# Gated two-branch attention block followed by a routed sixteen-expert feed-forward layer

A Trainium2 kernel in Tile, and a series of changes to it. Each change is traced through the code, then its result is given.

The kernel computes a softmax branch and a stick-breaking branch of attention, gates and projects them, normalises the result and routes 512 tokens to 16 experts. The expert loop runs eight steps `c` per expert `e`; the down projection for expert `e - 1`, with the accumulating `scatter` into `x1d` for experts up to 13, stands at step `AHEAD = 4` of expert `e`, and expert 15's down projection follows the loop. Experts from `SMALL = 10` on use 64 token slots, and `general` handles tokens beyond capacity in a runtime loop under `tc.If`. The last normalisation takes most rows from `base`, then overwrites the rows of experts 12 to 15 through `again` and `scatter_out`. While `ordered[0]` is set, instructions passed through `ko` keep program order on their engine, and tracked accesses to tiles and DRAM give the semaphores between engines and DMA queues.

## The kernel

This version passes the check below. Parts that the changes do not touch are left out, as marked.

~~~python
from contextlib import ExitStack
import concourse.bass as bass
import concourse.tile as tile
from concourse import mybir
from concourse._compat import with_exitstack
F32 = mybir.dt.float32
F32R = mybir.dt.float32r
BF = mybir.dt.bfloat16
I32 = mybir.dt.int32
AF = mybir.ActivationFunctionType
OP = mybir.AluOpType
AX = mybir.AxisListType
P = 128
S = 512
D = 1024
KT = D // P
NT = S // P
HD = 64
NE = 16
DE = 512
CAP = 128
NS = 3
NR = NE - NS
SMALL = 10
TWICE = NE - 3, NE - 1
FINAL = NE - 3
HS = 64
ALPHA = 2.0 ** 0.25
EPS = 1e-5
SCALE = HD ** -0.5
NEG = -1.0e30
BIG = 16384
TINY = 2.0 ** -126
NG = 8
NRAW = 24
GB = 1
NRAW3 = 11
AHEAD = 4
LOADC = 2, 0
GENERAL = 12, 3
SPX = 1
PLAIN0 = 4
RAW1 = 2
EARLY = 2
RING = 4
NXG = 2
LASTP = 180
WARM = 8
# ... lines 49 to 52 left out
def kernel_body(ctx: ExitStack, tc: tile.TileContext, xT, x, wq, wv, relr, wupa, wupb, wout,
                      ln1g, ln1b, wrt, brt, gbc, wg, wu, wd, ln2g, ln2b, out):
    nc = tc.nc
    PSUM = bass.MemoryType.PSUM
    def sb(name, bufs=1, side="left"):
        return tc.tile_pool(name=name, bufs=bufs, side=side, reuse_waits="tile")
    def ps(name):
        return tc.tile_pool(name=name, bufs=1, space=PSUM, reuse_waits="tile")
    const = ctx.enter_context(sb("const"))
    ring = ctx.enter_context(sb("ring"))
    dram = ctx.enter_context(tc.tile_pool(name="dram", bufs=1, space=bass.MemoryType.DRAM))
    ctx.enter_context(nc.allow_non_contiguous_dma(reason="row layouts"))
    x1d = dram.tile([S, D], F32, name="x1d")
    x1k = dram.tile([S, D], F32, name="x1k")
    jp = const.tile([P, P], I32, name="jp")
    nc.gpsimd.iota(jp, pattern=[[1, P]], base=0, channel_multiplier=-1)
    ident = const.tile([P, P], F32, name="ident")
    nc.vector.tensor_scalar(ident, jp, 0.0, None, op0=OP.is_equal)
    identb = const.tile([P, P], BF, name="identb")
    nc.vector.tensor_scalar(identb, jp, 0.0, None, op0=OP.is_equal)
    tri = const.tile([P, P], BF, name="tri")
    nc.vector.tensor_scalar(tri, jp, 0.0, None, op0=OP.is_gt)
    mhalf = const.tile([P, 1], F32, name="mhalf")
    nc.gpsimd.memset(mhalf, -0.5)
    ones = const.tile([P, P], BF, name="ones")
    nc.gpsimd.memset(ones, 1.0)
    slots = const.tile([P, P], F32, name="slots")
    nc.gpsimd.iota(slots, pattern=[[1, P]], base=1, channel_multiplier=0,
                   allow_small_or_imprecise_dtypes=True)
    c4 = const.tile([P, 4], F32, name="c4")
    nc.gpsimd.iota(c4, pattern=[[-1, 4]], base=4, channel_multiplier=0, allow_small_or_imprecise_dtypes=True)
    tie = const.tile([P, 4, 4], F32, name="tie")
    nc.gpsimd.iota(tie, pattern=[[-1, 4], [1, 4]], base=0, channel_multiplier=0, allow_small_or_imprecise_dtypes=True)
    nc.vector.tensor_scalar(tie, tie, 0.0, -TINY, op0=OP.is_lt, op1=OP.mult)
    tokf = const.tile([P, NT, NE], F32, name="tokf")
    nc.gpsimd.iota(tokf, pattern=[[P, NT], [0, NE]], base=BIG, channel_multiplier=1,
                   allow_small_or_imprecise_dtypes=True)
    part = const.tile([P, 1], BF, name="part")
    nc.gpsimd.iota(part, pattern=[[0, 1]], base=0, channel_multiplier=1, allow_small_or_imprecise_dtypes=True)
    aux = const.tile([P, NT], BF, name="aux")
    nc.gpsimd.iota(aux, pattern=[[P, NT]], base=-BIG, channel_multiplier=0,
                   allow_small_or_imprecise_dtypes=True)
    ordered, pe_order = [False], [False]
    def ko(ins):
        pe = pe_order[0] and ins.ins.engine == mybir.EngineType.PE
        return tc.keep_in_program_order(ins) if ordered[0] or pe else ins
    def split_hi(raw, eng="a"):
        hi = ring.tile([P, 1024], F32R, name="whi", bufs=RING)
        lo = ring.tile([P, 1024], F32R, name="wlo", bufs=RING)
        if eng == "a":
            ko(nc.scalar.activation(hi, raw, AF.Copy))
        else:
            ko(nc.vector.tensor_copy(hi, raw))
        return raw, hi, lo
    def split_lo(raw, hi, lo, eng="v"):
        e = nc.vector if eng == "v" else nc.gpsimd
        ko(e.tensor_tensor(lo, raw, hi.bitcast(F32), op=OP.subtract))
        return hi, lo
    def split(raw, eng="a", leng="v"):
        return split_lo(*split_hi(raw, eng), leng)
    def split_w(src):
        raw = raw1.tile([P, 1024], F32, name="raw", bufs=RAW1)
        nc.sync.dma_start(raw, src)
        return split(raw)
    def busy(o, n):
        for _ in range(n):
            ko(nc.tensor.matmul(o.rearrange("p (k f) -> p k f", k=4), ones, ones[:, None, :].to_broadcast([P, 4, P]),
                                start=True, stop=True))
    def mm3(o, ahi, alo, bhi, blo, start, stop):
        ko(nc.tensor.matmul(o, ahi, bhi, start=start, stop=False))
        ko(nc.tensor.matmul(o, ahi, blo, start=False, stop=False))
        ko(nc.tensor.matmul(o, alo, bhi, start=False, stop=stop))
# ... lines 125 to 135 left out
    sbmask = at.tile([P, P], BF, name="sbmask")
    nc.vector.tensor_scalar(sbmask, jp, 0.0, NEG, op0=OP.is_ge, op1=OP.mult)
    xhi = xpool.tile([P, KT, S], F32R, name="xhi")
    xlo = xpool.tile([P, KT, S], F32R, name="xlo")
    VT = []
    OH = [opool.tile([P, 4, S], F32R, name=f"ohi{b}") for b in range(2)]
    OL = [opool.tile([P, 4, S], F32R, name=f"olo{b}") for b in range(2)]
    def load_x(c, first):
        raw = at.tile([P, 1024], F32, name="xr", bufs=2)
        if c == 0:
            w = raw1.tile([P, 1024], F32, name="raw", bufs=RAW1)
            hi = ring.tile([P, 1024], F32R, name="whi", bufs=RING)
            lo = ring.tile([P, 1024], F32R, name="wlo", bufs=RING)
# ... lines 149 to 165 left out
    def values(b):
        VT.append(at.tile([P, NT, 512], F32, name=f"v{b}"))
        acc = [aps.tile([P, 512], F32, name="s" if i < 2 else "tp", bufs=2) for i in range(NT)]
# ... lines 169 to 179 left out
    def project(col, done, psum=None):
        st = {}
        def step(kt):
            if kt == 0:
                st["w"] = split_w(wq[col])
                st["o"] = psum() if psum else aps.tile([P, S], F32, name="pj", bufs=3)
            hi, lo = st["w"]
            cs = slice(kt * P, (kt + 1) * P)
            mm3(st["o"], hi[:, cs], lo[:, cs], xhi[:, kt], xlo[:, kt], kt == 0, kt == KT - 1)
            if kt == KT - 1:
                done(st["o"])
        return [lambda kt=kt: step(kt) for kt in range(KT)]
    def qk_proj(b, pr):
        heads = [[], []]
        sgn = -SCALE if b == 0 else SCALE
        def q_done(pq):
            for h in range(2):
                hs = slice(h * HD, (h + 1) * HD)
                q = at.tile([P, S], F32R, name="q", bufs=4)
                nc.scalar.activation(q[0:HD], pq[hs], AF.Copy, scale=sgn)
                nc.vector.scalar_tensor_tensor(q[HD:P], pq[hs], sgn, q[0:HD].bitcast(F32),
                                               op0=OP.mult, op1=OP.subtract)
                heads[h].append(q)
        def k_done(pk):
            for h in range(2):
                hs = slice(h * HD, (h + 1) * HD)
                k1 = at.tile([P, S], F32R, name="k1", bufs=4)
                k2 = at.tile([P, S], F32R, name="k2", bufs=4)
# ... lines 208 to 214 left out
    def scores(hd, i, mask):
# ... lines 216 to 218 left out
        s = aps.tile([P, S], F32, name="s", bufs=2)
# ... lines 220 to 225 left out
    class Head:
        def __init__(self, b, pr, h, hd):
            self.b, self.h, self.head, self.hd = b, h, 2 * pr + h, hd
            self.p, self.off = [], 0
        def S(self, i):
            (self.softmax if self.b == 0 else self.sticks)(i)
        def softmax(self, i):
            if i == 0:
                self.tb = at.tile([P, S], F32, name="bt", bufs=2)
# ... lines 235 to 237 left out
                self.st = at.tile([P, 3, NT], F32, name="st", bufs=2)
# ... lines 239 to 241 left out
            l = at.tile([P, S - P * (1 - i % 2)], F32, name=f"l{i % 2}")
            nc.vector.tensor_tensor_reduce(l[:, :n], s[:, :n], self.tb[:, S - n:], scale=1.0, scalar=-NEG,
                                           op0=OP.add, op1=OP.min, accum_out=st[:, 0, i:i + 1])
            p = at.tile([P, n], F32, name=f"p{i}", bufs=2 if i else 1)
# ... lines 246 to 250 left out
        def sticks(self, i):
            n = (i + 1) * P
            s = scores(self.hd, i, True)
            kp = at.tile([P, S - P * (1 - i % 2)], F32, name=f"l{i % 2}")
            nc.scalar.activation(kp[:, :n], s[:, :n], AF.Sigmoid, scale=-1.0)
            bt = at.tile([P, S], F32, name="bt", bufs=2)
            nc.scalar.activation(bt[:, :n], s[:, :n], AF.Sigmoid)
            g = at.tile([P, S - P * (1 - i % 2)], F32, name=f"g{i % 2}")
            nc.vector.tensor_tensor_scan(g[:, :n][:, ::-1], kp[:, :n][:, ::-1], kp[:, :n][:, ::-1],
                                         1.0, op0=OP.mult, op1=OP.bypass)
            p = at.tile([P, n], F32, name=f"p{i}", bufs=2 if i else 1)
# ... lines 262 to 264 left out
        def T(self, u):
            if u == 0:
                self.pT = at.tile([P, 1280], F32, name="pT", bufs=3)
            tp = aps.tile([P, S], F32, name="tp", bufs=2)
# ... lines 269 to 279 left out
    def gate(c, b, g, psum=None):
        def done(pg):
            if phase[0]:
                nc.scalar.activation(g, pg, AF.Sigmoid)
            else:
                nc.scalar.activation(g, pg, AF.Copy)
                logits.append(g)
        return project(24 + 8 * b + c, done, psum)
    early, queue, phase = {}, [], [0]
    for n in range(NG):
        c, b = divmod(n, 2)
        early[c, b] = gpool.tile([P, S], F32, name=f"ge{n}")
        queue += gate(c, b, early[c, b])
    def run(steps, n=KT):
        for f in steps[:n]:
            f()
        del steps[:n]
    pe_order[0] = True
    pairs = [(b, pr) for b in range(2) for pr in range(4)]
    busy(aps.tile([P, S], F32, name="pv", bufs=1), WARM)
# ... lines 300 to 305 left out
    def products(pi):
        b, pr = pairs[pi]
        pv = aps.tile([P, S], F32, name="pv", bufs=1)
        off = 0
        for j in range(NT):
            n = S - j * P
            for h in range(2):
                H = heads_[2 * pi + h]
# ... lines 314 to 320 left out
    for k in range(2 * len(pairs)):
# ... lines 322 to 326 left out
        H = Head(b, pr, k % 2, heads[k % 2])
        if k % 2 == 0:
            nxt = None
            if k // 2 + 1 < len(pairs):
                Q, K, nxt = qk_proj(*pairs[k // 2 + 1])
                F = [Q, K]
            else:
                F = [queue, queue]
# ... lines 335 to 376 left out
    xn = [raw3.tile([P, D], F32, name=f"raw{NRAW + 8 + i}") for i in range(NT)]
    lnw = x1p.tile([P, 2, D], F32, name="lnw")
    nc.scalar.dma_start(lnw[:, 0], ln1g.to_broadcast([P, D]))
    nc.scalar.dma_start(lnw[:, 1], ln1b.to_broadcast([P, D]))
    wr = mp.tile([P, KT, NE], F32, name="wr")
    nc.scalar.dma_start(wr, wrt.rearrange("(k p) e -> p k e", p=P))
    gb = mp.tile([P, 2, KT], F32, name="gb")
    nc.scalar.dma_start(gb, gbc)
    onesf = mp.tile([P, P], F32, name="onesf")
    nc.gpsimd.memset(onesf, 1.0)
    br = mp.tile([1, NE], F32, name="br")
    nc.scalar.dma_start(br, brt)
    wrb = mp.tile([P, KT, NE], F32, name="wrb")
# ... lines 390 to 393 left out
    MH, ML = ([raw3.tile([P, KT, P], F32R, name=f"raw{NRAW + 2 * i + n}") for i in range(NT)] for n in range(2))
    rsum = mp.tile([P, 2, NE], F32, name="rsum")
# ... lines 396 to 398 left out
    pgb = mps.tile([P, 2, NE], F32, name="tx")
    nc.tensor.matmul(pgb, onesf, rsum, start=True, stop=True)
    gbw = mp.tile([P, 2, NE], F32, name="gbw")
    nc.vector.tensor_copy(gbw, pgb)
    wo = []
    for c2 in range(KT // 2):
        gates = {}
        for c in (2 * c2, 2 * c2 + 1):
            for b in range(2):
                if (c, b) in early:
                    g = early[c, b]
                else:
                    g = gpool.tile([P, S], F32, name=f"ge{(2 * c + b) % NG}")
                    run(gate(c, b, g, lambda: mps.tile([P, S], F32, name="a", bufs=3)))
                gates[c, b] = g
        for b, wup in enumerate((wupa, wupb)):
            hi, lo = split_w(wup[c2])
            for c in (2 * c2, 2 * c2 + 1):
                g = gates[c, b]
                pu = mps.tile([P, S], F32, name="a", bufs=3)
# ... lines 419 to 436 left out
    for n in [0, 1, 2, 3, 20, 21, 22, 23, 4, 5, 6, 7, 8, 9, 10, 11, 12, 13, 14, 15, 16, 17, 18, 19]:
        rawp.tile([P, 1024], F32, name=f"raw{n}")
    xgb = [keep.tile([P, D], F32, name=f"xg{j}") for j in range(NXG)]
# ... lines 440 to 445 left out
    def slot(n):
        if n < nwo:
            return n
        n -= nwo
        first = lap1 + second
        return first[n] if n < len(first) else lap[(n - len(first)) % len(lap)]
    def place(n, dt=F32):
        return (rawp if n < NRAW else raw3).tile([P, 1024], dt, name=f"raw{n}")
    def big(dt=F32):
        n = slot(nbig[0])
        nbig[0] += 1
        return place(n, dt)
    def load2(src):
        raw = big()
        nc.sync.dma_start(raw, src)
        return raw
# ... lines 462 to 473 left out
    issued, known = [0], {}
    def chunk(e, src, c):
        if e < NS:
            return src[e, c]
        if e not in known:
            ins, vals = nc.values_load_multi_w_load_instructions(
                eid[0:1, e - NS:e - NS + 1], engines=(mybir.EngineType.SP,), min_val=NS, max_val=NE - 1,
                skip_runtime_bounds_check_because="the sum of NS..NE-1 times a row that holds a single one")
            ko(ins[0])
            known[e] = vals[0]
        return src[bass.ds(known[e], 1), c].rearrange("o p f -> p (o f)")
    def prefetch():
        m = issued[0]
        if m < len(stream):
            issued[0] += 1
            n = order[m]
            raw = xgb[m - 2] if 2 <= m < 4 else big()
            ko(nc.sync.dma_start(raw, chunk(*stream[n])))
            loaded[n] = raw
# ... lines 493 to 495 left out
    def next_w(hi=False):
        n = splits.pop(0)
        used.append(n)
        if hi:
            return split_hi(loaded[n])
        r = split(loaded[n])
        if n >= 4:
            prefetch()
        return r
    def next_plain():
        prefetch()
        return loaded[plain.pop(0)]
    po = [mps.tile([P, 512], F32, name="o", bufs=4) for _ in range(NT)]
# ... lines 509 to 516 left out
    stt = [mp.tile([P, 2, 6], F32, name=f"lnst{i}") for i in range(NT)]
    def residual(i, hf, po):
        hs = slice(hf * 512, (hf + 1) * 512)
        ko(nc.vector.scalar_tensor_tensor(xn[i][:, hs], xn[i][:, hs], ALPHA, po, op0=OP.mult, op1=OP.add))
        ko(nc.vector.bn_stats(stt[i][:, hf], xn[i][:, hs]))
# ... lines 522 to 526 left out
    def small(name, dt=F32):
        return mp.tile([P, NT, NE], dt, name=name)
    lofs = small("lofs")
    lg = keep.tile([P, NT, NE], F32, name="lg")
    mb = keep.tile([P, NT, NE], BF, name="mb")
    pos = keep.tile([P, NT, NE], F32, name="pos")
    vmax = keep.tile([P, NT], F32, name="vmax")
    rs = keep.tile([P, NT], F32, name="rs")
    idx = keep.tile([P, NE], I32, name="idx")
    lp = mps.tile([P, 2, NT, NE], F32, name="tx")
    mvs = []
    def bc(t, n):
        return t[:, :, None].to_broadcast([P, NT, n])
    xts = {}
    def router_t(i, hf):
        tp = mps.tile([P, 512], F32, name="a", bufs=3)
# ... lines 543 to 545 left out
        xt = xts[i, hf] = mp.tile([P, 512], F32, name=f"g{hf}", bufs=GB)
# ... lines 547 to 551 left out
    def router_m(i, hf):
        for k in range(4):
            ko(nc.tensor.matmul(lp[:, hf, i], xts[i, hf][:, k * P:(k + 1) * P], wr[:, 4 * hf + k],
                                start=k == 0, stop=k == 3))
    def norm_stats(i):
        mv = mp.tile([P, 4], F32, name="lnmv", bufs=4)
        mvs.append(mv)
        ko(nc.vector.bn_aggr(mv[:, 0:2], stt[i].rearrange("p a b -> p (a b)")))
        ko(nc.vector.tensor_scalar(mv[:, 1:2], mv[:, 1:2], EPS, None, op0=OP.add))
        ko(nc.gpsimd.tensor_tensor(rs[:, i:i + 1], mv[:, 1:2], mhalf, op=OP.pow))
    def offset_mean(i):
        ko(nc.vector.scalar_tensor_tensor(lofs[:, i], gbw[:, 0], mvs[i][:, 0:1], lp[:, 0, i],
                                          op0=OP.mult, op1=OP.subtract))
    def offsets(i):
        mv = mvs[i]
        ko(nc.vector.tensor_tensor(mv[:, 2:3], mv[:, 1:2], rs[:, i:i + 1], op=OP.mult))
        ko(nc.vector.scalar_tensor_tensor(lofs[:, i], gbw[:, 1], mv[:, 2:3], lofs[:, i],
                                          op0=OP.mult, op1=OP.subtract))
    x1s = xn
    def norm(i):
        mv = mvs[i]
        ko(nc.vector.scalar_tensor_tensor(xn[i], xn[i], mv[:, 0:1], lnw[:, 0], op0=OP.subtract, op1=OP.mult))
        ko(nc.vector.scalar_tensor_tensor(xn[i], xn[i], rs[:, i:i + 1], lnw[:, 1], op0=OP.mult, op1=OP.add))
    def store(d, i, hs=slice(0, D)):
        ko(nc.sync.dma_start(d[i * P:(i + 1) * P, hs], x1s[i][:, hs]))
    pp = mps.tile([P, NT, NE], F32, name="o", bufs=4)
    def route(i):
# ... lines 579 to 581 left out
        gm, en, og, d, c, rk = (mp.tile([P] + sh, F32, name=n) for n, sh in (
            ("gm", [4]), ("en", [4]), ("og", [4]), ("d", [4, 4, 4]), ("c", [4, 4, 4]), ("rk", [4, 4])))
        kk = mp.tile([P, 1], F32, name="kk")
# ... lines 585 to 594 left out
    def place_tokens(i):
        ko(nc.vector.scalar_tensor_tensor(pos[:, i], pp[:, i], 1.0, mb[:, i], op0=OP.add, op1=OP.mult))
    def positions(i, place=True):
        ko(nc.tensor.matmul(pp[:, i], tri, mb[:, i], start=True, stop=i == 0))
        for j in range(i):
            ko(nc.tensor.matmul(pp[:, i], ones, mb[:, j], start=False, stop=j == i - 1))
        if place:
            place_tokens(i)
    def slot_onehot(e):
        oh = (ep if e == 2 else keep).tile([P, NT, P], BF, name="hl" if e == 2 else f"oh{e % 2}")
        n = HS if e >= SMALL and e not in TWICE else P
        of = slots
        if e in TWICE:
            of = ep.tile([P, 512], F32, name="gl1")[:, :P]
# ... lines 609 to 614 left out
    def onehot_first(a, b):
        ko(nc.vector.tensor_tensor(ohf[:, a:b], slots[:, None, :].to_broadcast([P, b - a, P]),
                                   pos[:, a:b, 0:1].to_broadcast([P, b - a, P]), op=OP.is_equal))
    def slot_rows(e, oh, pi):
        for i in range(NT):
            ko(nc.tensor.matmul(pi, oh[:, i], part, start=i == 0, stop=False))
            ko(nc.tensor.matmul(pi, oh[:, i], aux[:, i:i + 1], start=False, stop=i == NT - 1))
    def slot_tables(a, b, name="th"):
        pi = eps_.tile([P, b - a, 5], F32, name=name)
        m = HS if a >= SMALL and a not in TWICE else P
        for e in range(a, b):
            oh = lateoh.pop(e)
            for i in range(NT):
                ko(nc.tensor.matmul(pi[:m, e - a], oh[:, i, :m], wp[:, i, e], start=i == 0, stop=i == NT - 1))
        rows = keep.tile([P, b - a, 1], F32, name="rows")
        ko(nc.vector.tensor_reduce(rows[:m], pi[:m, :, 3:5], axis=AX.X, op=OP.add))
        ko(nc.vector.tensor_scalar(idx[:m, a:b], rows[:m, :, 0], float(BIG), None, op0=OP.add))
        ko(nc.vector.tensor_reduce(wsl[:m, a:b], pi[:m, :, 0:3], axis=AX.X, op=OP.add))
    lateoh = {}
    p2 = {}
    def out_proj(i, a, b):
        ts = slice(i * P, (i + 1) * P)
        if a == 0:
            p2[i] = mps.tile([P, 512], F32, name="o", bufs=4)
# ... lines 639 to 647 left out
    for i in range(NT):
# ... lines 649 to 682 left out
        if i == 2:
            ohf = mp.tile([P, NT, P], F32, name="g0", bufs=GB)
# ... lines 685 to 692 left out
    xps = [mps.tile([P, 512], F32, name="o", bufs=4) for _ in range(2)]
    picks = [(i, kt) for i in range(NT) for kt in range(KT)]
    def pick(n):
        for _ in range(n):
            i, kt = picks.pop(0)
            ko(nc.tensor.matmul(xps[kt // 4][:, kt % 4 * P:(kt % 4 + 1) * P], xn[i][:, kt * P:(kt + 1) * P], ohf[:, i],
                                start=i == 0 and kt % 4 == 0, stop=i == NT - 1 and kt % 4 == 3))
# ... lines 700 to 718 left out
    pr = keep.tile([P, NT, NE], F32, name="pr")
    ko(nc.vector.tensor_tensor(pr, lg, bc(vmax, NE), op=OP.subtract))
    ko(nc.vector.tensor_tensor(pr, pr, bc(rs, NE), op=OP.mult))
    wet = keep.tile([P, NE, NT], F32, name="wet")
    wp = keep.tile([P, NT, NE, 5], BF, name="wp")
    nc.gpsimd.tensor_copy(wp[:, :, :, 3], part[:, None, :].to_broadcast([P, NT, NE]))
    nc.gpsimd.tensor_copy(wp[:, :, :, 4], bc(aux, NE))
    wsl = keep.tile([P, NE], F32, name="wsl")
    sm = keep.tile([P, NT, 1], F32, name="sm")
    def token_weights():
        wt = wet.rearrange("p e t -> p t e")
        for k, out in enumerate((pr, wt)):
            ko(nc.vector.tensor_reduce(sm, pr, axis=AX.X, op=OP.add))
            ko(nc.vector.reciprocal(sm, sm))
            ko(nc.vector.scalar_tensor_tensor(out, pr, (1.0, 1.0 / ALPHA)[k], sm.to_broadcast([P, NT, NE]),
                                              op0=OP.mult, op1=OP.mult))
            if k == 0:
                ko(nc.vector.tensor_tensor(pr, pr, mb, op=OP.mult))
    def weight_parts(rest, cs):
        for k in range(3):
            ko(nc.vector.tensor_copy(wp[:, :, cs, k], rest))
            if k < 2:
                ko(nc.vector.tensor_tensor(pr[:, :, cs], rest, wp[:, :, cs, k], op=OP.subtract))
                rest = pr[:, :, cs]
    pc = mps.tile([P, NE], F32, name="a", bufs=3)
    for i in range(NT):
        ko(nc.tensor.matmul(pc, ones, mb[:, i], start=i == 0, stop=i == NT - 1))
    cnt = keep.tile([P, NE], F32, name="cnt")
    cm = keep.tile([P, 1], F32, name="cm")
    bump = keep.tile([P, NE], F32, name="bump")
    nc.gpsimd.memset(bump, 0.0)
    eid = keep.tile([P, NR], I32, name="eid")
    pick(15)
    def gather(e):
        m = HS if e >= SMALL else P
        ko(nc.gpsimd.indirect_dma_start(
            out=xgb[e % NXG][:m], out_offset=None, in_=x1k,
            in_offset=bass.IndirectOffsetOnAxis(ap=idx[:m, e:e + 1], axis=0),
            bounds_check=S - 1, oob_is_err=False))
    xgt = {}
    xfirst = [place(NRAW + 8 + n, (F32R, F32)[n]).rearrange("p (k t) -> p k t", k=KT) for n in range(2)]
    for hf in range(2):
        xgt[0, hf] = [xfirst[hf][:, 4 * n:4 * n + 4] for n in range(2)]
    def split_first(hf, part):
        gh, gl = xgt[0, hf]
        t3_ = xps[hf].rearrange("p (k t) -> p k t", k=4)
        if hf == 1:
            ko(nc.scalar.activation(gh, t3_, AF.Copy))
        elif part == 0:
            ko(nc.scalar.activation(gh, t3_, AF.Copy))
        else:
            ko(nc.vector.tensor_tensor(gl, t3_, gh.bitcast(F32), op=OP.subtract))
    pre.append(next_w(hi=True))
    ko(nc.scalar.activation(pr, pr, AF.Exp))
    pre.append(next_w(hi=True))
    split_first(0, 0)
    pre.append(next_w(hi=True))
    split_first(1, 0)
    split_lo(*pre[1])
# ... lines 778 to 782 left out
    e_m.close()
    ep = ctx.enter_context(sb("ep"))
    eps_ = ctx.enter_context(ps("eps"))
    xtp = {}
    NN = NR * NR
    pb = ep.tile([P, 512], F32, name="gh1")[:, :NN].rearrange("p (a b) -> p a b", a=NR)
    rank = ep.tile([P, NR], F32, name="rank")
    eidf = ep.tile([P, NR], F32, name="eidf")
    posr = ep.tile([P, NT, NR], F32, name="posr")
    wer = ep.tile([P, NT, NR], F32, name="wer")
    cu = ep.tile([P, NR], F32, name="cu")
    def square():
        return ep.tile([P, D], F32, name="y")[:, :NN].rearrange("p (a b) -> p a b", a=NR)
    def ranks():
        ko(nc.vector.scalar_tensor_tensor(cu, slots[:, :NR], -1.0 / NE, cnt[:, NS:], op0=OP.mult, op1=OP.add))
        d = square()
        ko(nc.vector.tensor_tensor(d, cu[:, None, :].to_broadcast([P, NR, NR]), cu[:, :, None].to_broadcast([P, NR, NR]),
                                   op=OP.is_ge))
        ko(nc.vector.tensor_reduce(rank, d, axis=AX.X, op=OP.add))
        ko(nc.vector.tensor_tensor(pb, rank[:, None, :].to_broadcast([P, NR, NR]),
                                   slots[:, :NR, None].to_broadcast([P, NR, NR]), op=OP.is_equal))
        d = square()
        ko(nc.vector.tensor_tensor(d, pb, slots[:, None, NS - 1:NE - 1].to_broadcast([P, NR, NR]), op=OP.mult))
        ko(nc.vector.tensor_reduce(eidf, d, axis=AX.X, op=OP.add))
        ko(nc.vector.tensor_copy(eid, eidf))
    def by_rank(out, src):
        d = ep.tile([P, D], F32, name="y")[:, :NT * NN].rearrange("p (i a b) -> p i a b", i=NT, a=NR)
        ko(nc.vector.tensor_tensor(d, src[:, :, None, NS:].to_broadcast([P, NT, NR, NR]),
                                   pb[:, None].to_broadcast([P, NT, NR, NR]), op=OP.mult))
        ko(nc.vector.tensor_reduce(out, d, axis=AX.X, op=OP.add))
    def largest():
        ko(nc.vector.tensor_scalar(bump[:, NS:], rank, SMALL - NS + 0.5, float(CAP - HS), op0=OP.is_gt, op1=OP.mult))
        ko(nc.vector.tensor_tensor_reduce(cnt, cnt, bump, scale=1.0, scalar=0.0, op0=OP.add, op1=OP.max, accum_out=cm))
    def transpose_x(e, hf):
        xg = xgb[e % NXG]
        if e >= SMALL:
            if hf == 0:
                tp = xtp[e, hf] = eps_.tile([P, KT, HS], F32, name="tx")
# ... lines 821 to 823 left out
        tp = xtp[e, hf] = eps_.tile([P, 512], F32, name="tx")
# ... lines 825 to 827 left out
    def split_x(e, hf):
        if e >= SMALL:
            if hf == 0:
                xt = xgt[e] = ep.tile([P, KT, HS], F32, name=f"gh{e % 2}")
                tp = xtp.pop((e, 0))
                ko(nc.scalar.activation(xt[:, :4], tp[:, :4], AF.Copy))
                ko(nc.vector.tensor_copy(xt[:, 4:], tp[:, 4:]))
            return
        gh, gl = xgt[e, hf] = [ep.tile([P, 4, P], F32R, name=f"{n}{hf}") for n in ("gh", "gl")]
        t3_ = xtp.pop((e, hf)).rearrange("p (k t) -> p k t", k=4)
        ko(nc.scalar.activation(gh, t3_, AF.Copy))
        ko(nc.vector.tensor_tensor(gl, t3_, gh.bitcast(F32), op=OP.subtract))
    def weights():
        return pre.pop(0)[-2:]
    def ahead(**kw):
        if splits and len(pre) < RING - 1:
            pre.append(next_w(**kw))
    def down(e, hh, hl):
        py = [eps_.tile([P, 512], F32, name=f"py{j}") for j in range(2)]
        def mm(c, hf, hi, lo):
            ws = slice(hf * 512, (hf + 1) * 512)
            mm3(py[hf], hh[:, c], hl[:, c], hi[:, ws], lo[:, ws], c == 0, c == 3)
        for c in range(4):
            if e + 2 < NE and c in (0, 2):
                transpose_x(e + 2, c // 2)
                if c == 0:
# ... lines 854 to 858 left out
        y = ep.tile([P, D], F32, name="y")
        for hf in range(2):
            ko(nc.scalar.activation(y[:, hf * 512:(hf + 1) * 512], py[hf], AF.Copy))
        scatter(e, y)
    def scatter(e, y):
        m = HS if e >= SMALL else P
        ko(nc.gpsimd.indirect_dma_start(
            out=x1d, out_offset=bass.IndirectOffsetOnAxis(ap=idx[:m, e:e + 1], axis=0),
            in_=y[:m], in_offset=None, bounds_check=S - 1, oob_is_err=False, compute_op=OP.add))
    def down_small(e, ht):
        py = eps_.tile([P, 512], F32, name="pu", bufs=2)
        for c in range(4):
            if e + 2 < NE and c == 0:
                transpose_x(e + 2, 0)
                split_x(e + 2, 0)
# ... lines 874 to 879 left out
        y = ep.tile([P, D], F32, name="y")
        ko(nc.scalar.activation(y[:HS, :512], py[:HS], AF.Copy))
        ko(nc.vector.tensor_copy(y[:HS, 512:], py[HS:]))
        scatter(e, y)
    def general(most):
        def at_(n, shape=None, dt=F32):
            t = ring.tile([P, 1024], dt, name="wlo" if n in (2, 3) else "whi", bufs=RING)
            return t if shape is None else t[:, :shape[0] * shape[1]].rearrange("p (k t) -> p k t", k=shape[0])
        with tc.If(most > CAP):
            ov = at_(0)[:, :NT * NE].rearrange("p (i e) -> p i e", i=NT)
            nc.vector.tensor_tensor(ov, pos, bump[:, None].to_broadcast([P, NT, NE]), op=OP.add)
            nc.vector.tensor_scalar(ov, ov, float(CAP), -float(BIG), op0=OP.is_gt, op1=OP.mult)
            nc.vector.tensor_tensor(ov, ov, tokf, op=OP.add)
            oi = at_(1, dt=I32)[:, :NT * NE].rearrange("p (e i) -> p e i", e=NE)
            nc.vector.tensor_copy(oi.rearrange("p e t -> p t e"), ov)
            oid = dram.tile([P, NE, NT], I32, name="oid")
            nc.gpsimd.dma_start(oid, oi)
            wed = dram.tile([P, NE, NT], F32, name="wed")
            nc.gpsimd.dma_start(wed, wet)
            with tc.For_i(0, NE, 1) as ei:
                oe = ep.tile([P, 1, NT], I32, name="oe")
                nc.gpsimd.dma_start(oe, oid[:, bass.ds(ei, 1)])
                we = ep.tile([P, 1, NT], F32, name="we")
                nc.gpsimd.dma_start(we, wed[:, bass.ds(ei, 1)])
                for i in range(NT):
                    xi = at_(0)
                    nc.gpsimd.dma_start(xi, x1k[i * P:(i + 1) * P])
                    gx = at_(1, (KT, P))
                    for hf in range(2):
                        tp = eps_.tile([P, 512], F32, name="tx")
                        for k in range(4):
                            kt = 4 * hf + k
                            nc.tensor.transpose(tp[:, k * P:(k + 1) * P], xi[:, kt * P:(kt + 1) * P], ident)
                        nc.vector.tensor_copy(gx[:, 4 * hf:4 * hf + 4], tp.rearrange("p (k t) -> p k t", k=4))
                    gu = [eps_.tile([P, DE], F32, name=f"py{j}") for j in range(2)]
                    for w, src in enumerate((wg, wu)):
                        for c in range(4):
                            wt = at_(2 + c % 2, (2, DE))
                            nc.gpsimd.dma_start(wt, src[bass.ds(ei, 1), c].rearrange(
                                "o p (k f) -> p (o k) f", k=2))
                            for k in range(2):
# ... lines 921 to 925 left out
                    tp = eps_.tile([P, 512], F32, name="tx")
# ... lines 927 to 931 left out
                    for hf in range(2):
                        yp = eps_.tile([P, 512], F32, name="th")
                        for c in range(2):
                            wt = at_(2 + c % 2, (2, 512))
                            nc.gpsimd.dma_start(wt, wd[bass.ds(ei, 1), 2 * c:2 * c + 2, :,
                                                       hf * 512:(hf + 1) * 512].rearrange(
                                                           "o k p f -> p (o k) f"))
                            for k in range(2):
                                nc.tensor.matmul(yp, ht[:, 2 * c + k], wt[:, k],
                                                 start=c + k == 0, stop=c + k == 2)
                        nc.scalar.activation(y[:, hf * 512:(hf + 1) * 512], yp, AF.Copy,
                                             scale=we[:, 0, i:i + 1])
                    nc.gpsimd.indirect_dma_start(
                        out=x1d, out_offset=bass.IndirectOffsetOnAxis(ap=oe[:, 0, i:i + 1], axis=0),
                        in_=y, in_offset=None, bounds_check=S - 1, oob_is_err=False,
                        compute_op=OP.add)
    def hidden_t(h):
        tp = eps_.tile([P, 512], F32, name="th")
        for k in range(4):
            ko(nc.tensor.transpose(tp[:, k * P:(k + 1) * P], h[:, k * P:(k + 1) * P], ident))
        hh = ep.tile([P, 4, P], F32R, name="hh")
        hl = ep.tile([P, 4, P], F32R, name="hl")
        t3_ = tp.rearrange("p (k t) -> p k t", k=4)
        ko(nc.scalar.activation(hh, t3_, AF.Copy))
        ko(nc.vector.tensor_tensor(hl, t3_, hh.bitcast(F32), op=OP.subtract))
        return hh, hl
    def hidden_small(h):
        tp = eps_.tile([P, 4, HS], F32, name="th")
        for k in range(4):
            ko(nc.tensor.transpose(tp[:, k], h[:HS, k * P:(k + 1) * P], ident[:HS, :HS]))
        ht = ep.tile([P, 4, HS], F32, name="hl")
        ko(nc.scalar.activation(ht[:, :2], tp[:, :2], AF.Copy))
        ko(nc.vector.tensor_copy(ht[:, 2:], tp[:, 2:]))
        return ht
    def spare(name, dt=F32):
        return ring.tile([P, D], dt, name=name, bufs=RING)
    lnw2, base, ids, again, rstd2 = [], [], {}, {}, {}
    def final_loads():
        for src in (ln2g, ln2b):
            lnw2.append(spare("whi"))
            ko(nc.scalar.dma_start(lnw2[-1], src.to_broadcast([P, D])))
        for i in range(NT):
            base.append(spare(("whi", "wlo")[i // 2]))
            ko(nc.scalar.dma_start(base[i], x1d[i * P:(i + 1) * P]))
    def pair_rows(e):
        ids[e] = ep.tile([P, 1], I32, name="ids", bufs=2)
        ko(nc.vector.tensor_copy(ids[e][:HS], idx[:HS, e:e + 1]))
        ko(nc.vector.tensor_copy(ids[e][HS:], idx[HS:, e + 1:e + 2]))
        again[e] = big()
        ko(nc.gpsimd.indirect_dma_start(
            out=again[e], out_offset=None, in_=x1d, in_offset=bass.IndirectOffsetOnAxis(ap=ids[e], axis=0),
            bounds_check=S - 1, oob_is_err=False))
    def norm2_stats(key, halves):
        st = ep.tile([P, 2, 6], F32, name="st")
        mv = rstd2[key] = ep.tile([P, 4], F32, name="mv", bufs=2)
        for hf in range(2):
            ko(nc.vector.bn_stats(st[:, hf], halves[hf]))
        ko(nc.vector.bn_aggr(mv[:, 0:2], st.rearrange("p a b -> p (a b)")))
        ko(nc.vector.tensor_scalar(mv[:, 1:2], mv[:, 1:2], EPS / ALPHA ** 2, None, op0=OP.add))
        ko(nc.gpsimd.tensor_tensor(mv[:, 2:3], mv[:, 1:2], mhalf, op=OP.pow))
    def norm2_apply(key, o, src, ws):
        mv = rstd2[key]
        for k, (i, v, w) in enumerate(zip(src, ws, ws)):
            ko(nc.vector.scalar_tensor_tensor(o[:, v], i, mv[:, 0:1], lnw2[0][:, w], op0=OP.subtract, op1=OP.mult))
        for v in ws:
            ko(nc.vector.scalar_tensor_tensor(o[:, v], o[:, v], mv[:, 2:3], lnw2[1][:, v], op0=OP.mult, op1=OP.add))
    halves = [slice(0, 512), slice(512, D)]
    def norm2_tile(i, part):
        if part == 0:
            norm2_stats(i, [base[i][:, v] for v in halves])
        else:
            norm2_apply(i, base[i], [base[i]], [slice(0, D)])
            ko(nc.sync.dma_start(out[i * P:(i + 1) * P], base[i]))
    def scatter_out(e, o):
        ko(nc.gpsimd.indirect_dma_start(
            out=out, out_offset=bass.IndirectOffsetOnAxis(ap=ids[e], axis=0),
            in_=o, in_offset=None, bounds_check=S - 1, oob_is_err=False))
    def norm2_pair(e, part):
        if part == 0:
            norm2_stats("p", [again[e][:, v] for v in halves])
        else:
            norm2_apply("p", again[e], [again[e]], [slice(0, D)])
            scatter_out(e, again[e])
    def same_tokens(e):
        gid = ep.tile([P, 1], F32, name="gid")
        ko(nc.vector.tensor_copy(gid, ids[e]))
        diag = spare("wlo")[:, :P]
        ko(nc.vector.tensor_scalar(diag, ident, gid, None, op0=OP.mult))
        rows = eps_.tile([P, P], F32, name="py0")
        onesf = ep.tile([P, 512], F32, name="gl0")[:, :P]
        nc.gpsimd.memset(onesf, 1.0)
        ko(nc.tensor.matmul(rows, onesf, diag, start=True, stop=True))
        same = spare("wlo")[:, :P]
        ko(nc.vector.tensor_scalar(same, rows, gid, None, op0=OP.is_equal))
        return same
    pz = []
    def copy_last(e, py):
        es = slice(0, HS) if e == NE - 2 else slice(HS, P)
        ko(nc.scalar.activation(ylast[es, :512], py[:HS], AF.Copy))
        ko(nc.vector.tensor_copy(ylast[es, 512:], py[HS:]))
    def finish_hidden(e, h):
        return hidden_t(h) if e < SMALL else (hidden_small(h),)
    for e in range(NE):
        few, last = e >= SMALL, e == NE - 1
        if few:
            pgu = [eps_.tile([P, DE], F32, name="pg", bufs=2)]
        else:
            pgu = [eps_.tile([P, DE], F32, name=n, bufs=2) for n in ("pg", "pu")]
        for c in range(8):
            if c == SPX and e:
                split_x(e, 1)
            if c == 2 and e:
                hid = finish_hidden(e - 1, h)
            if e == 0 and c in (5, 7):
                transpose_x(1, c // 2 - 2)
                if c == 5:
                    split_x(1, 0)
            if c == AHEAD and e:
                py = (down if e <= SMALL else down_small)(e - 1, *hid)
                if last:
                    ylast = big()
                    copy_last(e - 1, py)
                if e == NE - 2:
                    pair_rows(NE - 4)
                    pair_rows(NE - 2)
            if e == 0 and c == 4:
                lateoh[1] = oh1
                slot_tables(0, 3)
                gather(2)
            if e == 1 and c == 1:
                slot_tables(3, 4)
            if c == 6 and e and e + 3 < NE:
                slot_tables(e + 3, e + 4)
            if few:
                if c % 2 == 0:
                    wgc = next_plain()
                else:
                    wuc = next_plain()
                    for k in range(2):
                        ws = slice(k * 512, (k + 1) * 512)
                        kt = c // 2 * 2 + k
                        for o, w in ((slice(HS, P), wgc), (slice(0, HS), wuc)):
                            ko(nc.tensor.matmul(pgu[0][o], xgt[e][:, kt], w[:, ws], start=kt == 0, stop=kt == KT - 1))
            elif e == 0 and c >= PLAIN0:
                w = next_plain()
                for k in range(2):
# ... lines 1078 to 1087 left out
            if e == 0 and c == 0:
                pi = eps_.tile([P, 1], F32, name="th")
# ... lines 1090 to 1095 left out
                token_weights()
            if e == 0 and c == 1:
                weight_parts(wet.rearrange("p e t -> p t e")[:, :, :NS], slice(0, NS))
                lateoh[0] = slot_onehot(0)
                lateoh[2] = slot_onehot(2)
            if e == 0 and c == 3:
                by_rank(posr, pos)
            if e == 0 and c == 5:
                lateoh[3] = slot_onehot(3)
                by_rank(wer, wet.rearrange("p e t -> p t e"))
            if e == 0 and c == 6:
                weight_parts(wer, slice(NS, NE))
            if e == 1 and c == 6:
                largest()
                ci = keep.tile([P, 1], I32, name="ci")
                ko(nc.vector.tensor_copy(ci, cm))
            if c == 7:
                h = ep.tile([P, DE], F32, name="hh")
# ... lines 1114 to 1122 left out
            if (e, c) == LOADC:
                most = nc.values_load(ci[0:1, 0:1], min_val=0, max_val=S + CAP)
            if c == 3 and e and e + 3 < NE:
                lateoh[e + 3] = slot_onehot(e + 3)
            if c == 3 and e and e + 2 < NE:
                gather(e + 2)
            if (e, c) == GENERAL:
                ordered[0] = False
                general(most)
                ordered[0] = True
            if (e, c) == (FINAL, 2):
                final_loads()
            for k in range(2 * NT):
                if (e, c) == (FINAL + (5 + 2 * k) // 8, (5 + 2 * k) % 8):
                    norm2_tile(k // 2, k % 2)
            if last and c == 5:
                norm2_pair(NE - 4, 0)
                same = same_tokens(NE - 2)
                for hf in range(2):
                    pz.append(eps_.tile([P, 512], F32, name=f"py{hf}"))
                    ko(nc.tensor.matmul(pz[hf], ident, again[NE - 2][:, halves[hf]], start=True, stop=False))
            if last and c == 6:
                norm2_pair(NE - 4, 1)
    busy(eps_.tile([P, 512], F32, name="tx"), WARM3)
    hid = finish_hidden(NE - 1, h)
    busy(eps_.tile([P, 512], F32, name="tx"), WARM4)
    copy_last(NE - 1, down_small(NE - 1, *hid))
    for hf in range(2):
        ko(nc.tensor.matmul(pz[hf], same, ylast[:, halves[hf]], start=False, stop=True))
    norm2_stats("z", pz)
    norm2_apply("z", again[NE - 2], pz, halves)
    scatter_out(NE - 2, again[NE - 2])
def kernel(x, w_in, rel_bias, w_up_a, w_up_b, w_out, ln1_g, ln1_b, w_router, b_router,
           w_gate, w_up, w_down, ln2_g, ln2_b):
    import numpy as np
    import concourse.bacc as bacc
    from concourse.bass_utils import run_bass_kernel_spmd
    c = np.ascontiguousarray
# ... lines 1161 to 1167 left out
    def up(a):
        return c(a[0].reshape(4, P, 4, 256).transpose(2, 1, 0, 3)).reshape(4, P, 1024)
    def pairs(a):
        return c(a.reshape(NE, 4, 2, P, DE).transpose(0, 1, 3, 2, 4)).reshape(NE, 4, P, 2 * DE)
    wo = c(w_out[0].reshape(4, 2, P, 2, 512).transpose(3, 0, 2, 1, 4)).reshape(2, 4, P, 1024)
    host = {
        "xT": c(x2.T), "x": c(x2), "wq": wq, "wv": wv, "relr": relr, "wupa": up(w_up_a),
        "wupb": up(w_up_b), "wout": wo, "ln1g": c(ln1_g), "ln1b": c(ln1_b), "wrt": c(w_router),
        "brt": c(b_router.reshape(1, NE)),
        "gbc": c(np.stack([ln1_g.reshape(KT, P).T, ln1_b.reshape(KT, P).T], axis=1)), "wg": pairs(w_gate[0]), "wu": pairs(w_up[0]),
        "wd": c(w_down[0]).reshape(NE, 4, P, D),
        "ln2g": c(ln2_g), "ln2b": c(ln2_b),
    }
    nc = bacc.Bacc("TRN2", target_bir_lowering=False, num_devices=1)
    arrays, args = {}, []
    for name, a in host.items():
        arrays[f"in_{name}_dram"] = a
        args.append(nc.dram_tensor(f"in_{name}_dram", a.shape, mybir.dt.from_np(a.dtype),
                                   kind="ExternalInput").ap())
    args.append(nc.dram_tensor("out_0_dram", (S, D), F32, kind="ExternalOutput").ap())
    with tile.TileContext(nc, schedule_with_timeline_sim=True) as tc:
        kernel_body(tc, *args)
    r = run_bass_kernel_spmd(nc, [arrays], core_ids=[0])
    return r.results[0]["out_0_dram"].reshape(1, S, D)
~~~

## The check

Each version is built for the chip and then run in the instruction-level simulator with its race detector on. The run must end, and the outputs must be finite and agree with the reference within bounds. A version can fail by a data race (a PSUM bank conflict among them), a semaphore race, a deadlock, NaN or inf, wrong values, a read of memory that it has not written, or a refusal by the build. The simulator fills memory that was never written with NaN and refuses most reads of bytes that still belong to an earlier tile. Tile gives a tile its slot at its first write; tiles of one tag take their slots in the order in which the code first writes them, while other ready work may be reordered; a deadlock over slots is found when the kernel is built.

## Change 1, to the kernel above

~~~diff
--- before.py
+++ after.py
@@ -24,6 +24,7 @@
 SMALL = 10
 TWICE = NE - 3, NE - 1
 FINAL = NE - 3
+NORM2 = (13, 7), (14, 0), (14, 1), (14, 2), (14, 4), (14, 5), (14, 6), (15, 0)
 HS = 64
 ALPHA = 2.0 ** 0.25
 EPS = 1e-5
@@ -1130,18 +1131,19 @@
                 ordered[0] = False
                 general(most)
                 ordered[0] = True
-            if (e, c) == (FINAL, 2):
+            if (e, c) == (FINAL, 1):
                 final_loads()
-            for k in range(2 * NT):
-                if (e, c) == (FINAL + (5 + 2 * k) // 8, (5 + 2 * k) % 8):
+            for k, at_c in enumerate(NORM2):
+                if (e, c) == at_c:
                     norm2_tile(k // 2, k % 2)
-            if last and c == 5:
+            if last and c == 1:
                 norm2_pair(NE - 4, 0)
+            if last and c == 4:
                 same = same_tokens(NE - 2)
                 for hf in range(2):
                     pz.append(eps_.tile([P, 512], F32, name=f"py{hf}"))
                     ko(nc.tensor.matmul(pz[hf], ident, again[NE - 2][:, halves[hf]], start=True, stop=False))
-            if last and c == 6:
+            if last and c == 3:
                 norm2_pair(NE - 4, 1)
     busy(eps_.tile([P, 512], F32, name="tx"), WARM3)
     hid = finish_hidden(NE - 1, h)
~~~

The change issues `final_loads` one step earlier, sets the `norm2_tile` steps by a `NORM2` table, and moves `norm2_pair` and `same_tokens` to earlier steps of the last expert. Two things are to be checked: whether `base` is loaded from `x1d` after every scatter its rows need, and whether each `norm2_tile` store to `out` precedes the `scatter_out` that overwrites some of its rows.

Up to expert 13, `scatter` for expert `e - 1` is called at step (e, 4), so expert 11's stands at (12, 4), and `general` with its scatters at (12, 3). `final_loads` stands at (13, 1), and expert 12's scatter at (13, 4). `base` therefore holds experts 0 to 11. Rows of experts 12 and 13 come from `again[12]`, gathered by `pair_rows(NE - 4)` at (14, 4) after `down_small` for 13 has scattered; 14 and 15 are added in `pz`. No row needs a later scatter from `base`.

The odd entries of `NORM2` store to `out` at (14, 0), (14, 2), (14, 5) and (15, 0). `scatter_out` for 12 stands at (15, 3), and for 14 after the loop. The stores issue on `nc.sync`, the scatters on `nc.gpsimd`; both write `out`, and the tracked write-after-write dependency puts a semaphore wait between them in this order.

Each `mv` is last read before the next key's statistics start, so two slots suffice. `same_tokens` at (15, 4) reads `ids[14]`, written at (14, 4).

Verdict: it passes the check.

Result: the version passed the check.

## Change 2, on top of change 1

~~~diff
--- before.py
+++ after.py
@@ -24,7 +24,8 @@
 SMALL = 10
 TWICE = NE - 3, NE - 1
 FINAL = NE - 3
-NORM2 = (13, 7), (14, 0), (14, 1), (14, 2), (14, 4), (14, 5), (14, 6), (15, 0)
+NORM2 = ((13, 7), 0, 0), ((14, 0), 0, 1), ((14, 1), 1, 0), ((14, 2), 2, 0), ((14, 3), 3, 0), ((14, 4), 1, 1), ((14, 5), 2, 1), \
+    ((14, 7), 3, 1)
 HS = 64
 ALPHA = 2.0 ** 0.25
 EPS = 1e-5
@@ -881,7 +882,10 @@
         y = ep.tile([P, D], F32, name="y")
         ko(nc.scalar.activation(y[:HS, :512], py[:HS], AF.Copy))
         ko(nc.vector.tensor_copy(y[:HS, 512:], py[HS:]))
-        scatter(e, y)
+        if e == FINAL - 1:
+            held.append((e, y))
+        else:
+            scatter(e, y)
     def general(most):
         def at_(n, shape=None, dt=F32):
             t = ring.tile([P, 1024], dt, name="wlo" if n in (2, 3) else "whi", bufs=RING)
@@ -897,14 +901,16 @@
             nc.gpsimd.dma_start(oid, oi)
             wed = dram.tile([P, NE, NT], F32, name="wed")
             nc.gpsimd.dma_start(wed, wet)
+            oid = oid.rearrange("p e t -> p (e t)")
+            wed = wed.rearrange("p e t -> p (e t)")
             with tc.For_i(0, NE, 1) as ei:
-                oe = ep.tile([P, 1, NT], I32, name="oe")
-                nc.gpsimd.dma_start(oe, oid[:, bass.ds(ei, 1)])
-                we = ep.tile([P, 1, NT], F32, name="we")
-                nc.gpsimd.dma_start(we, wed[:, bass.ds(ei, 1)])
-                for i in range(NT):
+                with tc.For_i(0, NT, 1) as ti:
+                    oe = ep.tile([P, 1], I32, name="oe")
+                    nc.gpsimd.dma_start(oe, oid[:, bass.ds(ei * NT + ti, 1)])
+                    we = ep.tile([P, 1], F32, name="we")
+                    nc.gpsimd.dma_start(we, wed[:, bass.ds(ei * NT + ti, 1)])
                     xi = at_(0)
-                    nc.gpsimd.dma_start(xi, x1k[i * P:(i + 1) * P])
+                    nc.gpsimd.dma_start(xi, x1k[bass.ds(ti * P, P)])
                     gx = at_(1, (KT, P))
                     for hf in range(2):
                         tp = eps_.tile([P, 512], F32, name="tx")
@@ -941,9 +947,9 @@
                                 nc.tensor.matmul(yp, ht[:, 2 * c + k], wt[:, k],
                                                  start=c + k == 0, stop=c + k == 2)
                         nc.scalar.activation(y[:, hf * 512:(hf + 1) * 512], yp, AF.Copy,
-                                             scale=we[:, 0, i:i + 1])
+                                             scale=we)
                     nc.gpsimd.indirect_dma_start(
-                        out=x1d, out_offset=bass.IndirectOffsetOnAxis(ap=oe[:, 0, i:i + 1], axis=0),
+                        out=x1d, out_offset=bass.IndirectOffsetOnAxis(ap=oe, axis=0),
                         in_=y, in_offset=None, bounds_check=S - 1, oob_is_err=False,
                         compute_op=OP.add)
     def hidden_t(h):
@@ -968,12 +974,9 @@
         return ring.tile([P, D], dt, name=name, bufs=RING)
     lnw2, base, ids, again, rstd2 = [], [], {}, {}, {}
     def final_loads():
-        for src in (ln2g, ln2b):
-            lnw2.append(spare("whi"))
-            ko(nc.scalar.dma_start(lnw2[-1], src.to_broadcast([P, D])))
         for i in range(NT):
             base.append(spare(("whi", "wlo")[i // 2]))
-            ko(nc.scalar.dma_start(base[i], x1d[i * P:(i + 1) * P]))
+            ko(nc.gpsimd.dma_start(base[i], x1d[i * P:(i + 1) * P]))
     def pair_rows(e):
         ids[e] = ep.tile([P, 1], I32, name="ids", bufs=2)
         ko(nc.vector.tensor_copy(ids[e][:HS], idx[:HS, e:e + 1]))
@@ -1025,7 +1028,7 @@
         same = spare("wlo")[:, :P]
         ko(nc.vector.tensor_scalar(same, rows, gid, None, op0=OP.is_equal))
         return same
-    pz = []
+    pz, held = [], []
     def copy_last(e, py):
         es = slice(0, HS) if e == NE - 2 else slice(HS, P)
         ko(nc.scalar.activation(ylast[es, :512], py[:HS], AF.Copy))
@@ -1052,9 +1055,6 @@
                 if last:
                     ylast = big()
                     copy_last(e - 1, py)
-                if e == NE - 2:
-                    pair_rows(NE - 4)
-                    pair_rows(NE - 2)
             if e == 0 and c == 4:
                 lateoh[1] = oh1
                 slot_tables(0, 3)
@@ -1131,11 +1131,20 @@
                 ordered[0] = False
                 general(most)
                 ordered[0] = True
+            if (e, c) == (FINAL - 1, 4):
+                for src in (ln2g, ln2b):
+                    lnw2.append(spare("whi"))
+                    ko(nc.gpsimd.dma_start(lnw2[-1], src.to_broadcast([P, D])))
             if (e, c) == (FINAL, 1):
                 final_loads()
-            for k, at_c in enumerate(NORM2):
+            for at_c, i, part in NORM2:
                 if (e, c) == at_c:
-                    norm2_tile(k // 2, k % 2)
+                    norm2_tile(i, part)
+            if (e, c) == (FINAL + 1, 3):
+                scatter(*held.pop())
+            if e == NE - 2 and c == 6:
+                pair_rows(NE - 4)
+                pair_rows(NE - 2)
             if last and c == 1:
                 norm2_pair(NE - 4, 0)
             if last and c == 4:
~~~

The change interleaves the `norm2_tile` parts, holds one expert's scatter, moves the late loads and `pair_rows`, and makes the token loop in `general` dynamic. Two things are to be checked: whether the held `y` is scattered before the next `y` is written, and whether the two `mv` buffers suffice for all statistics live between a tile's part 0 and part 1.

`FINAL - 1` is 12, so `down_small` for expert 12 writes `y` at (13, 4) and appends it to `held`. `scatter(*held.pop())` stands at (14, 3). The next `y` is made by `down_small` for expert 13 at (14, 4). Tag `y` has one slot in `ep`, and its reader comes earlier in program order than its next writer, so this place holds.

Tag `mv` has `bufs=2`, and `bn_aggr` is each tile's first write. Key 0 takes a slot at (13, 7) and is last read by `norm2_apply` at (14, 0), which leaves two free. Key 1 takes one at (14, 1), key 2 the other at (14, 2): none free. At (14, 3) the `bn_aggr` of key 3 needs a third.

Key 1 is last read at (14, 4), key 2 at (14, 5). Those readers are `nc.vector` instructions under `ko`, as is the `bn_aggr`, and `ordered[0]` is `True` after `general`. They cannot move ahead of it. The `bn_aggr` waits for a release that only instructions behind it can cause, so the circle closes.

Verdict: it deadlocks.

Result: the version deadlocked.

~~~text
DeadlockException: Deadlock detected!
Tile mv_6315 (needed by I-6318, InstBNStatsAggregate from kernel.py::993) is waiting for a slot of tag 'mv' (without tag= or offset=, a tile's tag is its name) of pool 'ep' (bufs=2); all of that tag's slots are held by mv_6289, mv_6304.
If the tiles on a line above must be live at the same time, raise bufs= for their tag or give some of them another tag.
  line 1199, in kernel: with tile.TileContext(nc, schedule_with_timeline_sim=True) as tc:
~~~

## Change 3, on top of change 1

~~~diff
--- before.py
+++ after.py
@@ -24,7 +24,8 @@
 SMALL = 10
 TWICE = NE - 3, NE - 1
 FINAL = NE - 3
-NORM2 = (13, 7), (14, 0), (14, 1), (14, 2), (14, 4), (14, 5), (14, 6), (15, 0)
+NORM2 = ((13, 7), 0, 0), ((14, 0), 0, 1), ((14, 1), 1, 0), ((14, 2), 2, 0), ((14, 3), 3, 0), ((14, 4), 1, 1), ((14, 5), 2, 1), \
+    ((14, 7), 3, 1)
 HS = 64
 ALPHA = 2.0 ** 0.25
 EPS = 1e-5
@@ -791,7 +792,7 @@
     eidf = ep.tile([P, NR], F32, name="eidf")
     posr = ep.tile([P, NT, NR], F32, name="posr")
     wer = ep.tile([P, NT, NR], F32, name="wer")
-    cu = ep.tile([P, NR], F32, name="cu")
+    cu = eidf
     def square():
         return ep.tile([P, D], F32, name="y")[:, :NN].rearrange("p (a b) -> p a b", a=NR)
     def ranks():
@@ -881,7 +882,10 @@
         y = ep.tile([P, D], F32, name="y")
         ko(nc.scalar.activation(y[:HS, :512], py[:HS], AF.Copy))
         ko(nc.vector.tensor_copy(y[:HS, 512:], py[HS:]))
-        scatter(e, y)
+        if e == FINAL - 1:
+            held.append((e, y))
+        else:
+            scatter(e, y)
     def general(most):
         def at_(n, shape=None, dt=F32):
             t = ring.tile([P, 1024], dt, name="wlo" if n in (2, 3) else "whi", bufs=RING)
@@ -968,12 +972,9 @@
         return ring.tile([P, D], dt, name=name, bufs=RING)
     lnw2, base, ids, again, rstd2 = [], [], {}, {}, {}
     def final_loads():
-        for src in (ln2g, ln2b):
-            lnw2.append(spare("whi"))
-            ko(nc.scalar.dma_start(lnw2[-1], src.to_broadcast([P, D])))
         for i in range(NT):
             base.append(spare(("whi", "wlo")[i // 2]))
-            ko(nc.scalar.dma_start(base[i], x1d[i * P:(i + 1) * P]))
+            ko(nc.gpsimd.dma_start(base[i], x1d[i * P:(i + 1) * P]))
     def pair_rows(e):
         ids[e] = ep.tile([P, 1], I32, name="ids", bufs=2)
         ko(nc.vector.tensor_copy(ids[e][:HS], idx[:HS, e:e + 1]))
@@ -982,9 +983,10 @@
         ko(nc.gpsimd.indirect_dma_start(
             out=again[e], out_offset=None, in_=x1d, in_offset=bass.IndirectOffsetOnAxis(ap=ids[e], axis=0),
             bounds_check=S - 1, oob_is_err=False))
+    mv2 = ep.tile([P, NT + 2, 3], F32, name="mv")
     def norm2_stats(key, halves):
         st = ep.tile([P, 2, 6], F32, name="st")
-        mv = rstd2[key] = ep.tile([P, 4], F32, name="mv", bufs=2)
+        mv = rstd2[key] = mv2[:, len(rstd2)]
         for hf in range(2):
             ko(nc.vector.bn_stats(st[:, hf], halves[hf]))
         ko(nc.vector.bn_aggr(mv[:, 0:2], st.rearrange("p a b -> p (a b)")))
@@ -1025,7 +1027,7 @@
         same = spare("wlo")[:, :P]
         ko(nc.vector.tensor_scalar(same, rows, gid, None, op0=OP.is_equal))
         return same
-    pz = []
+    pz, held = [], []
     def copy_last(e, py):
         es = slice(0, HS) if e == NE - 2 else slice(HS, P)
         ko(nc.scalar.activation(ylast[es, :512], py[:HS], AF.Copy))
@@ -1052,9 +1054,6 @@
                 if last:
                     ylast = big()
                     copy_last(e - 1, py)
-                if e == NE - 2:
-                    pair_rows(NE - 4)
-                    pair_rows(NE - 2)
             if e == 0 and c == 4:
                 lateoh[1] = oh1
                 slot_tables(0, 3)
@@ -1131,11 +1130,20 @@
                 ordered[0] = False
                 general(most)
                 ordered[0] = True
+            if (e, c) == (FINAL - 1, 4):
+                for src in (ln2g, ln2b):
+                    lnw2.append(spare("whi"))
+                    ko(nc.gpsimd.dma_start(lnw2[-1], src.to_broadcast([P, D])))
             if (e, c) == (FINAL, 1):
                 final_loads()
-            for k, at_c in enumerate(NORM2):
+            for at_c, i, part in NORM2:
                 if (e, c) == at_c:
-                    norm2_tile(k // 2, k % 2)
+                    norm2_tile(i, part)
+            if (e, c) == (FINAL + 1, 3):
+                scatter(*held.pop())
+            if e == NE - 2 and c == 6:
+                pair_rows(NE - 4)
+                pair_rows(NE - 2)
             if last and c == 1:
                 norm2_pair(NE - 4, 0)
             if last and c == 4:
~~~

The change interleaves the `norm2_tile` parts, gives their statistics columns of one `mv2` tile, aliases `cu` to `eidf`, holds one scatter, and moves late loads and `pair_rows`. Two things are to be checked: whether each key keeps its own `mv2` column until its last read, and whether the held `y` reaches `x1d` before the next `y` and before `pair_rows` reads.

`mv2` is `[P, NT + 2, 3]`, six columns of three values, in one slot. In `mv = rstd2[key] = mv2[:, len(rstd2)]` the right side is evaluated before the key is stored. The keys come as 0, 1, 2, 3, "p", "z", so they get columns 0 to 5. `norm2_stats` writes indices 0 to 2 and `norm2_apply` reads 0 and 2. Tiles 1, 2 and 3 are all live at (14, 3), in separate columns, so none is overwritten before its last read. With 32-byte padding `mv2` takes 96 bytes where two `mv` slots took 64, and dropping `cu` returns 64, so `ep` does not grow. In `ranks` the one instruction that reads `cu` feeds, through `d`, `rank` and `pb`, the later write of `eidf`, so the alias loses nothing.

Expert 12's `y` is written at (13, 4) and scattered at (14, 3). Expert 13 writes the next `y` at (14, 4) and scatters it there. `pair_rows` gathers from `x1d` at (14, 6). Both scatters precede the gathers in program order, and the tracked read-after-write on `x1d` makes the gathers wait for their completion. The single `y` slot is released by the scatter at (14, 3).

Verdict: it passes the check.

Result: the version passed the check.

## Change 4, on top of change 3

~~~diff
--- before.py
+++ after.py
@@ -901,14 +901,16 @@
             nc.gpsimd.dma_start(oid, oi)
             wed = dram.tile([P, NE, NT], F32, name="wed")
             nc.gpsimd.dma_start(wed, wet)
+            oid = oid.rearrange("p e t -> p (e t)")
+            wed = wed.rearrange("p e t -> p (e t)")
             with tc.For_i(0, NE, 1) as ei:
-                oe = ep.tile([P, 1, NT], I32, name="oe")
-                nc.gpsimd.dma_start(oe, oid[:, bass.ds(ei, 1)])
-                we = ep.tile([P, 1, NT], F32, name="we")
-                nc.gpsimd.dma_start(we, wed[:, bass.ds(ei, 1)])
-                for i in range(NT):
+                with tc.For_i(0, NT, 1) as ti:
+                    oe = ep.tile([P, 1], I32, name="oe")
+                    nc.gpsimd.dma_start(oe, oid[:, bass.ds(ei * NT + ti, 1)])
+                    we = ep.tile([P, 1], F32, name="we")
+                    nc.gpsimd.dma_start(we, wed[:, bass.ds(ei * NT + ti, 1)])
                     xi = at_(0)
-                    nc.gpsimd.dma_start(xi, x1k[i * P:(i + 1) * P])
+                    nc.gpsimd.dma_start(xi, x1k[bass.ds(ti * P, P)])
                     gx = at_(1, (KT, P))
                     for hf in range(2):
                         tp = eps_.tile([P, 512], F32, name="tx")
@@ -945,9 +947,9 @@
                                 nc.tensor.matmul(yp, ht[:, 2 * c + k], wt[:, k],
                                                  start=c + k == 0, stop=c + k == 2)
                         nc.scalar.activation(y[:, hf * 512:(hf + 1) * 512], yp, AF.Copy,
-                                             scale=we[:, 0, i:i + 1])
+                                             scale=we)
                     nc.gpsimd.indirect_dma_start(
-                        out=x1d, out_offset=bass.IndirectOffsetOnAxis(ap=oe[:, 0, i:i + 1], axis=0),
+                        out=x1d, out_offset=bass.IndirectOffsetOnAxis(ap=oe, axis=0),
                         in_=y, in_offset=None, bounds_check=S - 1, oob_is_err=False,
                         compute_op=OP.add)
     def hidden_t(h):
~~~

The change turns the unrolled token loop in `general` into a nested `tc.For_i` that loads one column of `oid` and `wed` per iteration. Two things are to be checked: whether `ei * NT + ti` and `ti * P` select the same columns and rows as the unrolled loop, and whether `oe`, `we` and the `ring` tiles are written and released correctly across the inner loop's iterations.

`oid` and `wed` are `[P, NE, NT]`, and "p e t -> p (e t)" puts element (e, t) in column 4e + t. `ei` runs 0 to 15 and `ti` 0 to 3, so `ei * NT + ti` takes 0 to 63, each once, and equals the old `oe[:, 0, i:i + 1]` for the same expert and token tile. `ti * P` is 0, 128, 256 or 384; with length `P` the last block ends at row 512, which is `S`. `x1k` is thus read in the same four blocks, and `scale=we` gets the same `[P, 1]` column.

Each trip writes `oe` and `we` by DMA before the activation and the scatter read them, and neither is used outside the trip. The back edge is a drain and an all-engine barrier, so the next trip's writes do not meet this trip's readers. The printed body makes two `whi` tiles, `xi` and `gx`, on four slots. It makes 8 + 4 `wlo` tiles, and the name `wt` is rebound on every pass, so each is used only in its own pass and releases its slot for a later one.

Verdict: it passes the check.

Result: the version passed the check.

## Change 5, on top of change 3

~~~diff
--- before.py
+++ after.py
@@ -901,14 +901,16 @@
             nc.gpsimd.dma_start(oid, oi)
             wed = dram.tile([P, NE, NT], F32, name="wed")
             nc.gpsimd.dma_start(wed, wet)
+            oid = oid.rearrange("p e t -> p (e t)")
+            wed = wed.rearrange("p e t -> p (e t)")
             with tc.For_i(0, NE, 1) as ei:
-                oe = ep.tile([P, 1, NT], I32, name="oe")
-                nc.gpsimd.dma_start(oe, oid[:, bass.ds(ei, 1)])
-                we = ep.tile([P, 1, NT], F32, name="we")
-                nc.gpsimd.dma_start(we, wed[:, bass.ds(ei, 1)])
-                for i in range(NT):
+                with tc.For_i(0, NT, 1) as ti:
+                    oe = ep.tile([P, 1], I32, name="oe")
+                    nc.gpsimd.dma_start(oe, oid[:, bass.ds(ei * NT + ti, 1)])
+                    we = ep.tile([P, 1], F32, name="we")
+                    nc.gpsimd.dma_start(we, wed[:, bass.ds(ei * NT + ti, 1)])
                     xi = at_(0)
-                    nc.gpsimd.dma_start(xi, x1k[i * P:(i + 1) * P])
+                    nc.gpsimd.dma_start(xi, x1k[bass.ds(ti * P, P)])
                     gx = at_(1, (KT, P))
                     for hf in range(2):
                         tp = eps_.tile([P, 512], F32, name="tx")
@@ -945,9 +947,9 @@
                                 nc.tensor.matmul(yp, ht[:, 2 * c + k], wt[:, k],
                                                  start=c + k == 0, stop=c + k == 2)
                         nc.scalar.activation(y[:, hf * 512:(hf + 1) * 512], yp, AF.Copy,
-                                             scale=we[:, 0, i:i + 1])
+                                             scale=we)
                     nc.gpsimd.indirect_dma_start(
-                        out=x1d, out_offset=bass.IndirectOffsetOnAxis(ap=oe[:, 0, i:i + 1], axis=0),
+                        out=x1d, out_offset=bass.IndirectOffsetOnAxis(ap=oe, axis=0),
                         in_=y, in_offset=None, bounds_check=S - 1, oob_is_err=False,
                         compute_op=OP.add)
     def hidden_t(h):
@@ -972,6 +974,9 @@
         return ring.tile([P, D], dt, name=name, bufs=RING)
     lnw2, base, ids, again, rstd2 = [], [], {}, {}, {}
     def final_loads():
+        for src in (ln2g, ln2b):
+            lnw2.append(spare("whi"))
+            ko(nc.gpsimd.dma_start(lnw2[-1], src.to_broadcast([P, D])))
         for i in range(NT):
             base.append(spare(("whi", "wlo")[i // 2]))
             ko(nc.gpsimd.dma_start(base[i], x1d[i * P:(i + 1) * P]))
~~~

The change makes the token loop in `general` a nested `tc.For_i` and loads `ln2g` and `ln2b` in `final_loads` as well as at the earlier step. Two things are to be checked: whether the `whi` tiles of `lnw2` and `base` can all get slots among `RING` buffers while still-needed ones stay live, and whether `oe`, `we` and `xi` load the same data as before.

Two `whi` tiles go to `lnw2` at (12, 4). `final_loads` at (13, 1) adds `lnw2[2]` and `lnw2[3]`, then makes `base[0]` and `base[1]` on the same tag: six tiles for `RING = 4` slots. `norm2_apply` reads only `lnw2[0]` and `lnw2[1]`, the earlier pair, which keep two slots. Nothing but its own DMA accesses `lnw2[2]` or `lnw2[3]`, so each release depends on that load alone. Slots come from a free pool, so the two `base` tiles take these two once the unread loads have completed. Those loads stand before the `base` loads on the same `nc.gpsimd` queue, so no wait points at later code. On `wlo`, `base[2]`, `base[3]`, `diag` and `same` make four.

The flattened `oid` and `wed` have 16 × 4 = 64 columns. Expert `ei`, tile `ti` sits at `ei * NT + ti`, the element that the unrolled code took with `i`. `xi` reads 128 rows from `ti * P`, and 384 + 128 is 512. All three are written at the head of each trip, before their readers.

Verdict: it passes the check.

Result: the version passed the check.

## Change 6, to the kernel above

~~~diff
--- before.py
+++ after.py
@@ -790,7 +790,7 @@
     eidf = ep.tile([P, NR], F32, name="eidf")
     posr = ep.tile([P, NT, NR], F32, name="posr")
     wer = ep.tile([P, NT, NR], F32, name="wer")
-    cu = ep.tile([P, NR], F32, name="cu")
+    cu = eidf
     def square():
         return ep.tile([P, D], F32, name="y")[:, :NN].rearrange("p (a b) -> p a b", a=NR)
     def ranks():
@@ -981,9 +981,10 @@
         ko(nc.gpsimd.indirect_dma_start(
             out=again[e], out_offset=None, in_=x1d, in_offset=bass.IndirectOffsetOnAxis(ap=ids[e], axis=0),
             bounds_check=S - 1, oob_is_err=False))
+    mv2 = ep.tile([P, NT + 2, 3], F32, name="mv")
     def norm2_stats(key, halves):
         st = ep.tile([P, 2, 6], F32, name="st")
-        mv = rstd2[key] = ep.tile([P, 4], F32, name="mv", bufs=2)
+        mv = rstd2[key] = mv2[:, len(rstd2)]
         for hf in range(2):
             ko(nc.vector.bn_stats(st[:, hf], halves[hf]))
         ko(nc.vector.bn_aggr(mv[:, 0:2], st.rearrange("p a b -> p (a b)")))
~~~

The change makes `cu` another name for `eidf` and replaces the rotating `mv` tiles of `norm2_stats` with columns of one `mv2` tile. Two things are to be checked: whether every read of `cu` in `ranks` comes before `eidf` is written, and whether `mv2[:, len(rstd2)]` gives each key a distinct column, inside the tile and wide enough for its statistics.

In `ranks` the first vector instruction writes `cu`, and the second, the `is_ge` compare, reads it twice into `d`. Then `rank` is reduced from `d`, `pb` is computed from `rank`, a second `d` is computed from `pb`, and only then does `tensor_reduce(eidf, d, ...)` write `eidf`. Every one of these needs the result of the one before it, so the write of `eidf` follows both reads of `cu` through the data alone. `eid` is copied from `eidf` after that, so it receives the reduced values.

`mv2` has `NT + 2` = 6 columns of 3. The index `len(rstd2)` is evaluated before the key is inserted; keys 0, 1, 2, 3, "p" and "z" are made once each in that order and get columns 0 to 5. `bn_aggr` writes indices 0 and 1, the power writes 2, and `norm2_apply` reads 0 and 2, so three values are enough. In `ep`, padded to 32 bytes, `mv` goes from 64 bytes to 96 while the 52-byte `cu`, padded to 64, disappears. The pool shrinks by 32 bytes.

Verdict: it passes the check.

Result: the version passed the check.
